# Phase `outputs`: the stores of `Y` to scratch move from the scalar queue to the sync queue, and the scalar engine's batch is reordered

A Trainium2 kernel in raw Bass, reviewed for correctness before it was run.

## The reference

~~~python
import math, functools
import jax, jax.numpy as jnp
from jax import lax
import numpy as np
D_MODEL = 1024
BATCH = 1
SEQ = 512
DEPTH = 2
DEC_BATCH = 8
DEC_SEQ = 1
PAST_LEN = 512
PAGE_SIZE = 128
N_A_LAYERS = DEPTH // 2
N_B_LAYERS = DEPTH - N_A_LAYERS
SSM_EXPAND = 2
SSM_WIDTH = SSM_EXPAND * D_MODEL
SSM_GROUP = 16
SSM_GROUPS = SSM_WIDTH // SSM_GROUP
SSM_STATE = 64
SSM_CHUNK = 128
DT_MIN = 0.001
DT_MAX = 0.1
HEAD_DIM = 64
N_HEADS = D_MODEL // HEAD_DIM
ATTN_WIDTH = N_HEADS * HEAD_DIM
DILATION_GROUPS = ((128, 1), (512, 4), (2048, 16))
N_GROUPS = len(DILATION_GROUPS)
MAX_WINDOW = max(w for w, _ in DILATION_GROUPS)
ALIBI_MAX_EXP = 8.0
RMS_EPS = 1e-6
NEG_INF = -1e30
kernel_name = 'yoco_s5_dilated_alibi_step'
def rms_norm(x, g):
    xf = x.astype(jnp.float32)
    y = xf * lax.rsqrt(jnp.mean(xf * xf, axis=-1, keepdims=True) + RMS_EPS)
    return (y * g.astype(jnp.float32)).astype(x.dtype)
def alibi_slopes():
    n = N_GROUPS * N_HEADS
    e = jnp.arange(1, n + 1, dtype=jnp.float32)
    return jnp.exp2(-ALIBI_MAX_EXP * e / n).reshape(N_GROUPS, N_HEADS)
def s5_discretize(lam_re, lam_im, log_dt, b_re, b_im):
    lam_re = lam_re.astype(jnp.float32)
    lam_im = lam_im.astype(jnp.float32)
    dt = jnp.exp(log_dt.astype(jnp.float32))[:, None]
    mag = jnp.exp(lam_re * dt)
    ab_re = mag * jnp.cos(lam_im * dt)
    ab_im = mag * jnp.sin(lam_im * dt)
    den = lam_re * lam_re + lam_im * lam_im
    num_re = ab_re - 1.0
    coef_re = (num_re * lam_re + ab_im * lam_im) / den
    coef_im = (ab_im * lam_re - num_re * lam_im) / den
    b_re = b_re.astype(jnp.float32)
    b_im = b_im.astype(jnp.float32)
    bb_re = coef_re[..., None] * b_re - coef_im[..., None] * b_im
    bb_im = coef_re[..., None] * b_im + coef_im[..., None] * b_re
    return ab_re, ab_im, bb_re, bb_im
def _complex_affine_combine(e1, e2):
    a1r, a1i, b1r, b1i = e1
    a2r, a2i, b2r, b2i = e2
    return (a2r * a1r - a2i * a1i,
            a2r * a1i + a2i * a1r,
            a2r * b1r - a2i * b1i + b2r,
            a2r * b1i + a2i * b1r + b2i)
def s5_scan(u, h0_re, h0_im, ab_re, ab_im, bb_re, bb_im, c_re, c_im):
    bsz, seq_len, _ = u.shape
    chunk = SSM_CHUNK if seq_len % SSM_CHUNK == 0 else seq_len
    n_chunks = seq_len // chunk
    ug = u.astype(jnp.float32).reshape(bsz, n_chunks, chunk, SSM_GROUPS, SSM_GROUP).transpose(1, 0, 2, 3, 4)
    a_re = jnp.broadcast_to(ab_re, (bsz, chunk) + ab_re.shape)
    a_im = jnp.broadcast_to(ab_im, (bsz, chunk) + ab_im.shape)
    def step(carry, u_blk):
        hr, hi = carry
        bu_r = jnp.einsum('bcgi,gpi->bcgp', u_blk, bb_re)
        bu_i = jnp.einsum('bcgi,gpi->bcgp', u_blk, bb_im)
        bu_r = bu_r.at[:, 0].add(ab_re * hr - ab_im * hi)
        bu_i = bu_i.at[:, 0].add(ab_re * hi + ab_im * hr)
        _, _, sr, si = lax.associative_scan(_complex_affine_combine, (a_re, a_im, bu_r, bu_i), axis=1)
        y = jnp.einsum('bcgp,gip->bcgi', sr, c_re) - jnp.einsum('bcgp,gip->bcgi', si, c_im)
        return (sr[:, -1], si[:, -1]), y
    (hr, hi), ys = lax.scan(step, (h0_re.astype(jnp.float32), h0_im.astype(jnp.float32)), ug)
    y = ys.transpose(1, 0, 2, 3, 4).reshape(bsz, seq_len, SSM_WIDTH)
    return y, hr, hi
def ssm_layer(x, h0_re, h0_im, norm_pre, w_in, lam_re, lam_im, log_dt, b_re, b_im,
              c_re, c_im, d_skip, w_glu, b_glu, w_out, norm_post):
    h = rms_norm(x, norm_pre)
    u, z = jnp.split(h @ w_in, 2, axis=-1)
    ab_re, ab_im, bb_re, bb_im = s5_discretize(lam_re, lam_im, log_dt, b_re, b_im)
    y, hr, hi = s5_scan(u, h0_re, h0_im, ab_re, ab_im, bb_re, bb_im,
                        c_re.astype(jnp.float32), c_im.astype(jnp.float32))
    y = (y + d_skip.astype(jnp.float32) * u.astype(jnp.float32)).astype(x.dtype)
    ga, gb = jnp.split(jax.nn.gelu(y) @ w_glu + b_glu, 2, axis=-1)
    y = ga * jax.nn.sigmoid(gb) * jax.nn.silu(z)
    out = y @ w_out
    return x + rms_norm(out, norm_post), hr, hi
def shared_kv(x, kv_norm, w_kv):
    bsz, seq_len, _ = x.shape
    kv = rms_norm(x, kv_norm) @ w_kv
    return kv.reshape(bsz, seq_len, 2, N_HEADS, HEAD_DIM)
def dilated_prompt_attn(q, slopes, n_strides, dilation, k, v):
    bsz, seq_len, nh, dh = q.shape
    n = seq_len // dilation
    qb_len = n_strides
    nb = -(-n // qb_len)
    n_pad = nb * qb_len
    rb = bsz * dilation
    def to_res(a):
        return a.reshape(bsz, n, dilation, nh, dh).transpose(0, 2, 1, 3, 4).reshape(rb, n, nh, dh).astype(jnp.float32)
    qr = jnp.pad(to_res(q), ((0, 0), (0, n_pad - n), (0, 0), (0, 0)))
    kr = jnp.pad(to_res(k), ((0, 0), (qb_len, n_pad - n), (0, 0), (0, 0)))
    vr = jnp.pad(to_res(v), ((0, 0), (qb_len, n_pad - n), (0, 0), (0, 0)))
    qb = qr.reshape(rb, nb, qb_len, nh, dh)
    def band(a):
        return jnp.concatenate([a[:, :n_pad].reshape(rb, nb, qb_len, nh, dh),
                                a[:, qb_len:].reshape(rb, nb, qb_len, nh, dh)], axis=2)
    kb, vb = band(kr), band(vr)
    scores = jnp.einsum('nbqhd,nbkhd->nbhqk', qb, kb) * (1.0 / math.sqrt(dh))
    qi = jnp.arange(qb_len)[:, None]
    kj = jnp.arange(2 * qb_len)[None, :]
    dist = qi + qb_len - kj
    key_idx = jnp.arange(nb)[:, None, None] * qb_len - qb_len + kj[None]
    mask = (dist >= 0) & (dist <= n_strides) & (key_idx >= 0)
    bias = -slopes.astype(jnp.float32)[:, None, None] * (dist * dilation).astype(jnp.float32)
    scores = jnp.where(mask[None, :, None], scores + bias[None, None], NEG_INF)
    lse = jax.nn.logsumexp(scores, axis=-1)
    p = jnp.exp(scores - lse[..., None])
    o = jnp.einsum('nbhqk,nbkhd->nbqhd', p, vb).reshape(rb, n_pad, nh, dh)[:, :n]
    o = o.reshape(bsz, dilation, n, nh, dh).transpose(0, 2, 1, 3, 4).reshape(bsz, seq_len, nh, dh)
    lse = lse.transpose(0, 1, 3, 2).reshape(rb, n_pad, nh)[:, :n]
    lse = lse.reshape(bsz, dilation, n, nh).transpose(0, 2, 1, 3).reshape(bsz, seq_len, nh)
    return o, lse
def dilated_sample_attn(q, slopes, n_strides, dilation, k_all, v_all, n_buf):
    _, t_new, _, dh = q.shape
    j = jnp.arange(n_strides + 1)
    rows = n_buf + jnp.arange(t_new)[:, None] - j[None, :] * dilation
    valid = rows >= 0
    rows_c = jnp.maximum(rows, 0)
    kg = k_all[:, rows_c].astype(jnp.float32)
    vg = v_all[:, rows_c].astype(jnp.float32)
    scores = jnp.einsum('bthd,btjhd->bhtj', q.astype(jnp.float32), kg) * (1.0 / math.sqrt(dh))
    scores = scores - slopes.astype(jnp.float32)[:, None, None] * (j * dilation).astype(jnp.float32)[None, None, :]
    scores = jnp.where(valid[None, None], scores, NEG_INF)
    lse = jax.nn.logsumexp(scores, axis=-1)
    p = jnp.exp(scores - lse[..., None])
    o = jnp.einsum('bhtj,btjhd->bthd', p, vg)
    return o, lse.transpose(0, 2, 1)
def dilated_mixer_layer(x, attn_fn, norm_pre, w_in, w_out, norm_post):
    bsz, seq_len, _ = x.shape
    h = rms_norm(x, norm_pre)
    proj = h @ w_in
    q = proj[..., :N_GROUPS * ATTN_WIDTH].reshape(bsz, seq_len, N_GROUPS, N_HEADS, HEAD_DIM)
    z = proj[..., N_GROUPS * ATTN_WIDTH:]
    slopes = alibi_slopes()
    outs, lses = [], []
    for g, (window, dilation) in enumerate(DILATION_GROUPS):
        o, lse = attn_fn(q[:, :, g], slopes[g], window // dilation, dilation)
        outs.append(o)
        lses.append(lse)
    wgt = jax.nn.softmax(jnp.stack(lses), axis=0)
    o = jnp.einsum('gblh,gblhd->blhd', wgt, jnp.stack(outs))
    o = o.reshape(bsz, seq_len, ATTN_WIDTH).astype(x.dtype) * jax.nn.silu(z)
    return x + rms_norm(o @ w_out, norm_post)
def trunk(x, h0_re, h0_im, kv_past, a_norm_pre, a_w_in, a_lam_re, a_lam_im, a_log_dt,
          a_b_re, a_b_im, a_c_re, a_c_im, a_d, a_w_glu, a_b_glu, a_w_out, a_norm_post,
          kv_norm, w_kv, b_norm_pre, b_w_in, b_w_out, b_norm_post):
    new_re, new_im = [], []
    attn_fn, kv_state = None, None
    for layer in range(DEPTH):
        if layer < N_A_LAYERS:
            x, hr, hi = ssm_layer(x, h0_re[layer], h0_im[layer], a_norm_pre[layer], a_w_in[layer],
                                  a_lam_re[layer], a_lam_im[layer], a_log_dt[layer], a_b_re[layer],
                                  a_b_im[layer], a_c_re[layer], a_c_im[layer], a_d[layer],
                                  a_w_glu[layer], a_b_glu[layer], a_w_out[layer], a_norm_post[layer])
            new_re.append(hr.astype(h0_re.dtype))
            new_im.append(hi.astype(h0_im.dtype))
            continue
        if layer == N_A_LAYERS:
            kv = shared_kv(x, kv_norm, w_kv)
            if kv_past is None:
                seq_len = x.shape[1]
                n_keep = min(MAX_WINDOW, seq_len)
                attn_fn = functools.partial(dilated_prompt_attn, k=kv[:, :, 0], v=kv[:, :, 1])
                kv_state = kv[:, seq_len - n_keep:]
            else:
                n_buf = kv_past.shape[1]
                kv_all = jnp.concatenate([kv_past.astype(kv.dtype), kv], axis=1)
                attn_fn = functools.partial(dilated_sample_attn, k_all=kv_all[:, :, 0],
                                            v_all=kv_all[:, :, 1], n_buf=n_buf)
                kv_state = kv_all[:, kv_all.shape[1] - n_buf:]
        lb = layer - N_A_LAYERS
        x = dilated_mixer_layer(x, attn_fn, b_norm_pre[lb], b_w_in[lb], b_w_out[lb], b_norm_post[lb])
    return x, jnp.stack(new_re), jnp.stack(new_im), kv_state
def setup_inputs(seed: int = 0) -> dict:
    key = jax.random.key(seed)
    ks = jax.random.split(key, 32)
    f32 = jnp.float32
    n_buf = min(MAX_WINDOW, PAST_LEN)
    nrm = lambda k, shape, s: jax.random.normal(k, shape, f32) * s
    lam_im = math.pi * jnp.arange(SSM_STATE, dtype=f32)
    return {
        'x_prompt': nrm(ks[0], (BATCH, SEQ, D_MODEL), 1.0),
        'x_sample': nrm(ks[1], (DEC_BATCH, DEC_SEQ, D_MODEL), 1.0),
        'state_s5_re': nrm(ks[2], (N_A_LAYERS, DEC_BATCH, SSM_GROUPS, SSM_STATE), 0.5),
        'state_s5_im': nrm(ks[3], (N_A_LAYERS, DEC_BATCH, SSM_GROUPS, SSM_STATE), 0.5),
        'cache_kv': nrm(ks[4], (DEC_BATCH, n_buf, 2, N_HEADS, HEAD_DIM), 1.0),
        'a_norm_pre': 1.0 + nrm(ks[5], (N_A_LAYERS, D_MODEL), 0.05),
        'a_w_in': nrm(ks[6], (N_A_LAYERS, D_MODEL, 2 * SSM_WIDTH), D_MODEL ** -0.5),
        'a_lam_re': -0.5 + nrm(ks[7], (N_A_LAYERS, SSM_GROUPS, SSM_STATE), 0.01),
        'a_lam_im': lam_im + nrm(ks[8], (N_A_LAYERS, SSM_GROUPS, SSM_STATE), 0.01),
        'a_log_dt': jax.random.uniform(ks[9], (N_A_LAYERS, SSM_GROUPS), f32, math.log(DT_MIN), math.log(DT_MAX)),
        'a_b_re': nrm(ks[10], (N_A_LAYERS, SSM_GROUPS, SSM_STATE, SSM_GROUP), (2 * SSM_GROUP) ** -0.5),
        'a_b_im': nrm(ks[11], (N_A_LAYERS, SSM_GROUPS, SSM_STATE, SSM_GROUP), (2 * SSM_GROUP) ** -0.5),
        'a_c_re': nrm(ks[12], (N_A_LAYERS, SSM_GROUPS, SSM_GROUP, SSM_STATE), SSM_STATE ** -0.5),
        'a_c_im': nrm(ks[13], (N_A_LAYERS, SSM_GROUPS, SSM_GROUP, SSM_STATE), SSM_STATE ** -0.5),
        'a_d': nrm(ks[14], (N_A_LAYERS, SSM_WIDTH), 1.0),
        'a_w_glu': nrm(ks[15], (N_A_LAYERS, SSM_WIDTH, 2 * SSM_WIDTH), SSM_WIDTH ** -0.5),
        'a_b_glu': nrm(ks[16], (N_A_LAYERS, 2 * SSM_WIDTH), 0.01),
        'a_w_out': nrm(ks[17], (N_A_LAYERS, SSM_WIDTH, D_MODEL), SSM_WIDTH ** -0.5),
        'a_norm_post': 1.0 + nrm(ks[18], (N_A_LAYERS, D_MODEL), 0.05),
        'kv_norm': 1.0 + nrm(ks[19], (D_MODEL,), 0.05),
        'w_kv': nrm(ks[20], (D_MODEL, 2 * ATTN_WIDTH), D_MODEL ** -0.5),
        'b_norm_pre': 1.0 + nrm(ks[21], (N_B_LAYERS, D_MODEL), 0.05),
        'b_w_in': nrm(ks[22], (N_B_LAYERS, D_MODEL, (N_GROUPS + 1) * ATTN_WIDTH), D_MODEL ** -0.5),
        'b_w_out': nrm(ks[23], (N_B_LAYERS, ATTN_WIDTH, D_MODEL), ATTN_WIDTH ** -0.5),
        'b_norm_post': 1.0 + nrm(ks[24], (N_B_LAYERS, D_MODEL), 0.05),
    }
def reference(x_prompt, x_sample, state_s5_re, state_s5_im, cache_kv, a_norm_pre, a_w_in,
              a_lam_re, a_lam_im, a_log_dt, a_b_re, a_b_im, a_c_re, a_c_im, a_d, a_w_glu,
              a_b_glu, a_w_out, a_norm_post, kv_norm, w_kv, b_norm_pre, b_w_in, b_w_out,
              b_norm_post):
    h0 = jnp.zeros((N_A_LAYERS, x_prompt.shape[0], SSM_GROUPS, SSM_STATE), x_prompt.dtype)
    y_prompt, p_re, p_im, p_kv = trunk(
        x_prompt, h0, h0, None, a_norm_pre, a_w_in, a_lam_re, a_lam_im, a_log_dt,
        a_b_re, a_b_im, a_c_re, a_c_im, a_d, a_w_glu, a_b_glu, a_w_out, a_norm_post,
        kv_norm, w_kv, b_norm_pre, b_w_in, b_w_out, b_norm_post)
    y_sample, s_re, s_im, s_kv = trunk(
        x_sample, state_s5_re, state_s5_im, cache_kv, a_norm_pre, a_w_in, a_lam_re, a_lam_im,
        a_log_dt, a_b_re, a_b_im, a_c_re, a_c_im, a_d, a_w_glu, a_b_glu, a_w_out, a_norm_post,
        kv_norm, w_kv, b_norm_pre, b_w_in, b_w_out, b_norm_post)
    return (y_prompt, y_sample, p_re, p_im, p_kv, s_re, s_im, s_kv)
_drawn_inputs = setup_inputs
def setup_inputs(seed=0):
    import zlib
    import numpy as np
    out = dict(_drawn_inputs(seed))
    spreads = {}
    factors = {'a_lam_re': 3.764, 'a_b_glu': 3.905}
    for name, (base, spread) in spreads.items():
        noise = np.random.default_rng([zlib.crc32(name.encode()), seed]).standard_normal(out[name].shape)
        drawn = base * np.exp(spread * noise) if base else spread * noise
        out[name] = __import__('jax').numpy.asarray(drawn.astype(out[name].dtype))
    for name, factor in factors.items():
        out[name] = (out[name] * factor).astype(out[name].dtype)
    return out
~~~

## The kernel before

This version passed the check below.

Parts that the change does not touch are left out, as marked.

~~~python
import math
from contextlib import ExitStack
import concourse.bass as bass
from concourse import mybir
F32 = mybir.dt.float32
F32R = mybir.dt.float32r
ALU = mybir.AluOpType
ACT = mybir.ActivationFunctionType
AX_X = mybir.AxisListType.X
P = 128
D = 1024
DT = D // P
W2 = 2048
WT = W2 // P
SEQ = 512
NS = 8
TOK = SEQ + NS
CUTS = ((0, 256), (256, TOK))
G = 128
NP = G // 2
CH = 16
ST = 64
L = 8
NC = SEQ // L
EPS = 1e-6
C_FIRST = NC + 1
C_LAST = C_FIRST + NS
YC = C_FIRST + NS
UC = C_LAST + NS
V_APRE, V_APOST, V_KV, V_BPRE, V_BPOST, V_D, V_BGLU = 0, 8, 16, 24, 32, 40, 56
NVEC = 88
N_HEADS = 16
HD = 64
SLOPE = [[2.0 ** (-8.0 * (g * N_HEADS + h + 1) / 48) for h in range(N_HEADS)] for g in range(3)]
# ... lines 35 to 46 left out
class Dense:
    def __init__(self, nc, mem, name, units, first):
        def sem(x):
            return nc.alloc_semaphore(f"{name}_{x}")
# ... lines 51 to 134 left out
def blocks(w):
    return w.rearrange("(k p) m -> p k m", p=P)
def cols(i, n=P):
    return bass.ds(i * n, n)
def paired(eng, start, end, body):
# ... lines 140 to 176 left out
def setup(nc, mem, ten, dram):
    R = mem.rest
    mem.XH, o = mem.at("XH", [P, C_LAST, 2, NP], R)
    mem.Ct, o = mem.at("Ct", [P, 2, NP, CH], o)
    mem.apow, o = mem.at("apow", [P, L + 1, 2, NP], o)
# ... lines 182 to 198 left out
    lrow, a = mem.at("lrow", [NP, 4, P], a)
    mem.ls, _ = mem.at("ls", [P, 4, NP], mem.p1_at + 4 * (2 * BG * UC + 2 * BP * 2 * P))
    acc, aux = mem.acc, mem.aux
    w_in = blocks(ten["a_w_in"][0, :, :])
    mem.u_proj = dn = Dense(nc, mem, "u_proj", 1, [w_in[:, :, cols(n)] for n in range(2)])
    with ExitStack() as ctx:
        def sem(x):
            return nc.alloc_semaphore(f"setup_{x}")
# ... lines 207 to 300 left out
        def _(v):
# ... lines 302 to 325 left out
            for ri in range(2):
                v.wait_ge(full, 14 + ri)
                v.tensor_copy(mem.XH[:, C_FIRST:C_LAST, ri, :], aux[2 + ri][:, :].rearrange("p (s c) -> p s c", s=NS))
class Norm:
    def __init__(self, nc, mem, name, at):
        def sem(x):
            return nc.alloc_semaphore(f"{name}_{x}")
# ... lines 333 to 398 left out
NB = 8
BG = G // NB
BP = BG // 2
def states(nc, mem, ten, dram):
    U = []
    o = mem.p1_at
    for s in range(2):
        t, o = mem.at(f"Ux{s}", [P, BG, UC], o)
        U.append(t)
    tab, o = mem.at("b_tab", [P, BP, 2, P], o)
# ... lines 409 to 425 left out
    with ExitStack() as ctx:
        def sem(x):
            return nc.alloc_semaphore(f"states_{x}")
# ... lines 429 to 441 left out
        def _(sp):
            def load(b):
                for i in range(2):
                    dn.load(sp, 2 * b + i, i, w[:, :, cols(2 * b + i)])
            def store_chunks(b, s, turn):
                sp.wait_ge(U_in[s], 160 * turn + 160)
                at = dram["u_chunks"][bass.ds(b, 1), :, :, :].rearrange("b p g n -> (b p) g n")
                sp.dma_start(at, U[s][:, :, 0:YC]).then_inc(chunks_stored[s], 16)
            def store_and_gather(b, s, turn):
                for i in range(2):
                    sp.wait_ge(u_copied, 2 * b + i + 1)
                    sp.dma_start(su[cols(2 * b + i), :], ust[i][:, :]).then_inc(u_stored, 16)
                sp.wait_ge(u_stored, 32 * b + 64)
                sp.wait_ge(x_full, 4 * b + 4)
                sp.wait_ge(chunks_stored[s], 16 * turn + 16)
                for j in range(L):
                    sp.dma_start(U[s][CH * j:CH * j + CH, :, 0:NC], su_p[j, :, cols(b, BG), :]).then_inc(U_in[s], 16)
                sp.dma_start(U[s][0:CH, :, C_FIRST:C_LAST], su_s[:, cols(b, BG), :]).then_inc(U_in[s], 16)
                sp.dma_start(U[s][P - CH:P, :, C_LAST:UC], su_s[:, cols(b, BG), :]).then_inc(U_in[s], 16)
            sp.sem_inc(u_stored, 32)
            for s in range(2):
# ... lines 463 to 512 left out
        def _(v):
# ... lines 514 to 571 left out
            def pairs(x, b):
                return x[:, cols(b, BP)]
            def build(b):
                def coef(z):
                    return mem.cb[:, :, z, cols(b, BP)].rearrange("p j c -> p c j").unsqueeze(3).broadcast_to([P, BP, L, CH])
                def inp(z):
                    return mem.Bt[:, z, cols(b, BP), :].unsqueeze(2).broadcast_to([P, BP, L, CH])
                for z in range(2):
                    v.wait_ge(mul_done, 6 * b + 3 * z + 1)
# ... lines 581 to 587 left out
                for e in range(2):
                    q = slice(64 * e, 64 * e + 64)
                    v.tensor_copy(cbd[q, :, 0, e, :], mem.Ct[q, 0, cols(b, BP), :])
                    ins = v.tensor_scalar(cbd[q, :, 1, e, :], mem.Ct[q, 1, cols(b, BP), :], -1.0, None, ALU.mult)
                ins.then_inc(tab_ready, 1)
            def copy_k(b):
                v.wait_ge(k_full, b + 1)
                v.tensor_copy(mem.Ksb[:, cols(b, BG), :], aux[2][:, 0:BG * CH].rearrange("p (g o) -> p g o", o=CH)).then_inc(k_free, 1)
            def copy_x(b):
                for r in range(4):
                    v.wait_ge(x_full, 4 * (b + 2) + r + 1)
                    x = aux[2 + r % 2][:, 0:4 * UC].rearrange("p (c z n) -> p c z n", c=2, z=2)
                    for z in range(2):
                        pair = bass.ds(b * BP + 2 * r, 2)
                        v.tensor_copy(mem.XH[:, 1:NC + 1, z, pair].rearrange("p n c -> p c n"), x[:, :, z, 0:NC])
                        ins = v.tensor_copy(mem.Xs[:, :, z, pair].rearrange("p n c -> p c n"), x[:, :, z, C_LAST:UC])
                    ins.then_inc(x_free, 1)
            build(0)
# ... lines 606 to 613 left out
        def _(pe):
# ... lines 615 to 646 left out
            def u_tiles(b):
                for i in range(2):
                    dn.tile(pe, 2 * b + i, i, b, mem.acth, mem.actl)
# ... lines 650 to 657 left out
            paired(pe, 2, NB, batch)
            inputs(NB - 1, 1, NB // 2 - 1)
def gate_and_scan(nc, mem, ten, dram):
    o = mem.p1_at
    zst = []
    for s in range(2):
        t, o = mem.at(f"z_out{s}", [P, TOK], o)
        zst.append(t)
    a8i, o = mem.at("a8_im_signed", [P, 2, NP], o)
    m1, o = mem.at("scan_m1", [P, 2, NP], o)
    m2, o = mem.at("scan_m2", [P, 2, NP], o)
    so, o = mem.at("state_out", [P, 2, NS + 1, NP], o)
    s1, o = mem.at("state_t1", [P, NS, NP], o)
    s2, o = mem.at("state_t2", [P, NS, NP], o)
    srow, o = mem.at("state_rows", [NP, 2, NS + 1, P], o)
    zer = mem.Bt
    aux = mem.aux
    w = blocks(ten["a_w_in"][0, :, :])
    kk = dram["k"].rearrange("i g (t o) -> i g t o", o=CH)
    with ExitStack() as ctx:
        def sem(x):
            return nc.alloc_semaphore(f"scan_{x}")
        dn = mem.z_proj
        z_copied, k_stored = sem("z_copied"), sem("k_stored")
        z_stored = [sem("z_stored0"), sem("z_stored1")]
        zeroed, step, fin, ended = sem("zeroed"), sem("step"), sem("final"), sem("states_ready")
        s_full, s_free, s_out = sem("rows_full"), sem("rows_moved"), sem("rows_stored")
        block = ctx.enter_context(nc.Block())
        @block.sync
        def _(sp):
            for s in range(2):
                sp.sem_inc(z_stored[s], 16)
            for j in range(L):
                sp.dma_start(kk[:, :, 14 - j, :], mem.Ksb[CH * j:CH * j + CH, :, :]).then_inc(k_stored, 16)
            sp.wait_ge(zeroed, 1)
            for t in range(7):
                sp.dma_start(kk[:, :, t, :], zer[0:CH, :, :, :].rearrange("p z c o -> p (z c) o")).then_inc(k_stored, 16)
            def store(m, i):
                sp.wait_ge(z_copied, m + 1)
                sp.dma_start(dram["z"][cols(m), :], zst[i][:, :]).then_inc(z_stored[i], 16)
            def tile(m, i, h):
                dn.load(sp, m, i, w[:, :, bass.ds(W2 + m * P, P)])
                store(m - 2, i)
            paired(sp, 2, WT, tile)
            for i in range(2):
                store(WT - 2 + i, i)
            sp.wait_ge(s_free, 5)
            for z, (pn, sn) in enumerate((("p_re", "s_re"), ("p_im", "s_im"))):
                sp.dma_start(ten[pn][0, 0, :, :].rearrange("(c e) p -> c (e p)", e=2), srow[:, z, 0, :]).then_inc(s_out, 16)
                sp.dma_start(ten[sn][0, :, :, :].rearrange("s (c e) p -> c s (e p)", e=2), srow[:, z, 1:NS + 1, :]).then_inc(s_out, 16)
            sp.wait_ge(s_out, 64)
            sp.wait_ge(k_stored, 16 * 15)
            for s in range(2):
                sp.wait_ge(z_stored[s], 16 * (WT // 2) + 16)
        @block.gpsimd
        def _(pool):
            pool.memset(zer[0:CH, :, :, :], 0.0).then_inc(zeroed, 1)
            paired(pool, 2, WT, lambda n, q, h: dn.split_lo(pool, n, q))
        @block.scalar
        def _(act):
            def silu(m, i, h):
                dn.wait_tile(act, m)
                act.wait_ge(z_stored[i], 16 * h + 16)
                act.activation(zst[i][:, :], columns(mem.acc[i]), ACT.Silu).then_inc(z_copied, 1)
                act.wait_ge(z_copied, m + 1)
                act.sem_inc(dn.acc_free[i], 1)
            def tile(m, i, h):
                silu(m - 2, i, h - 1)
                dn.split_hi(act, m, i, h)
            paired(act, 2, WT, tile)
            for i in range(2):
                silu(WT - 2 + i, i, WT // 2 - 1)
        @block.vector
        def _(v):
            a8 = mem.apow[:, L, 0, :].unsqueeze(1).broadcast_to([P, 2, NP])
            v.tensor_scalar(a8i[:, 0, :], mem.apow[:, L, 1, :], -1.0, None, ALU.mult)
            v.tensor_copy(a8i[:, 1, :], mem.apow[:, L, 1, :]).then_inc(step, 1)
            v.wait_ge(step, 1)
            with v.Fori(0, NC // 4) as h:
                for q in range(4):
                    c = 4 * h + q
                    was = mem.XH[:, bass.ds(c, 1), :, :].rearrange("p n z c -> p (n z) c")
                    now = mem.XH[:, bass.ds(c + 1, 1), :, :].rearrange("p n z c -> p (n z) c")
                    v.tensor_tensor(m1[:, :, :], was, a8, ALU.mult)
                    v.tensor_tensor(m2[:, 0, :], was[:, 1, :], a8i[:, 0, :], ALU.mult)
                    v.tensor_tensor(m2[:, 1, :], was[:, 0, :], a8i[:, 1, :], ALU.mult).then_inc(step, 1)
                    v.wait_ge(step, 3 * c + 2)
                    v.tensor_tensor(m1[:, :, :], m1[:, :, :], m2[:, :, :], ALU.add).then_inc(step, 1)
                    v.wait_ge(step, 3 * c + 3)
                    v.tensor_tensor(now, now, m1[:, :, :], ALU.add).then_inc(step, 1)
                    v.wait_ge(step, 3 * c + 4)
            count = [0]
            def link(ins):
                count[0] += 1
                ins.then_inc(fin, 1)
                v.wait_ge(fin, count[0])
            hr = mem.XH[:, C_FIRST:C_LAST, 0, :]
            hi = mem.XH[:, C_FIRST:C_LAST, 1, :]
            ar = mem.apow[:, 1, 0, :].unsqueeze(1).broadcast_to([P, NS, NP])
            ai = mem.apow[:, 1, 1, :].unsqueeze(1).broadcast_to([P, NS, NP])
            for z, (x, y, op) in enumerate(((hr, hi, ALU.subtract), (hi, hr, ALU.add))):
                v.tensor_copy(so[:, z, 0, :], mem.XH[:, NC, z, :])
                v.tensor_tensor(s1[:, :, :], x, ar, ALU.mult)
                link(v.tensor_tensor(s2[:, :, :], y, ai, ALU.mult))
                link(v.tensor_tensor(s1[:, :, :], s1[:, :, :], s2[:, :, :], op))
                link(v.tensor_tensor(so[:, z, 1:NS + 1, :], s1[:, :, :], mem.Xs[:, :, z, :], ALU.add))
            v.sem_inc(ended, 1)
            rows = srow[:, :, :, :].rearrange("p z s m -> p (z s) m")
            for r in range(5):
                n = min(4, 18 - 4 * r)
                v.wait_ge(s_full, r + 1)
                v.tensor_copy(rows[:, 4 * r:4 * r + n, :],
                              aux[r % 4][0:NP, 0:P * n].rearrange("p (s m) -> p s m", m=P)).then_inc(s_free, 1)
        @block.tensor
        def _(pe):
            dn.start(pe)
            paired(pe, 0, WT, lambda m, a, h: dn.tile(pe, m, a, h, mem.acth, mem.actl))
            pe.wait_ge(ended, 1)
            flat = so[:, :, :, :].rearrange("p z s c -> p (z s) c")
            for r in range(5):
                if r == 4:
                    pe.wait_ge(s_free, 1)
                for q in range(4 * r, min(4 * r + 4, 18)):
                    ins = nc.tensor.transpose(aux[r % 4][0:NP, P * (q % 4):P * (q % 4) + P], flat[:, q, :], mem.ident[:, :])
                ins.then_inc(s_full, 1)
def outputs(nc, mem, ten, dram):
    o = mem.p3_at
    T, U, C8, Y, hb, yt, ut = [], [], [], [], [], [], []
    for s in range(2):
        for name, shape, l in (("toeplitz", [P, BG, P], T), ("Uy", [P, BG, YC], U), ("Y", [P, BG, YC], Y),
                               ("h_spread", [P, 2, BP // 2, 2, YC], hb), ("y_in", [P, TOK], yt), ("u_in", [P, TOK], ut)):
            t, o = mem.at(f"{name}{s}", shape, o)
            l.append(t)
    o = mem.ring_at
    t1, o = mem.at("c_t1", [P, BP, L, CH], o)
    t2, o = mem.at("c_t2", [P, BP, L, CH], o)
    for s in range(2):
        t, o = mem.at(f"c_tab{s}", [P, BP, 2, P], o)
        C8.append(t)
    w_glu = blocks(ten["a_w_glu"][0, :, :])
    mem.glu = nxt = Dense(nc, mem, "glu", 2, [w_glu[:, 8 * n:8 * n + 8, W2:W2 + P] for n in range(2)])
    assert o <= mem.rest
    aux = mem.aux
    kk, su, sy = dram["k"], dram["u"], dram["y"]
    sy_p = sy[:, 0:SEQ].rearrange("(g i) (j c) -> j i g c", i=CH, j=L)
    sy_s = sy[:, SEQ:TOK].rearrange("(g i) s -> i g s", i=CH)
    with ExitStack() as ctx:
        def sem(x):
            return nc.alloc_semaphore(f"outputs_{x}")
        zeroed = sem("zeroed")
        T_in = [sem("T_in0"), sem("T_in1")]
        U_in = [sem("U_in0"), sem("U_in1")]
        y_full, y_copied = sem("y_full"), sem("y_copied")
        y_stored = [sem("y_stored0"), sem("y_stored1")]
        y_in, u_in = [sem("y_in0"), sem("y_in1")], [sem("u_in0"), sem("u_in1")]
        mul, tab, dense = sem("mul_done"), sem("tab_ready"), sem("h_dense")
        skip, gel, hi_r, lo_r = sem("skip_added"), sem("gelu_done"), sem("hi_ready"), sem("lo_ready")
        block = ctx.enter_context(nc.Block())
        @block.sync
        def _(sp):
            for s in range(2):
                sp.sem_inc(y_stored[s], 16)
            def load(b, s):
                sp.wait_ge(y_full, 2 * b + 2)
                for j in range(L):
                    sp.dma_start(T[s][CH * j:CH * j + CH, :, :], kk[:, cols(b, BG), CH * (7 - j):CH * (15 - j)]).then_inc(T_in[s], 16)
                u = dram["u_chunks"][bass.ds(b, 1), :, :, :].rearrange("b p g n -> (b p) g n")
                sp.dma_start(U[s][:, :, :], u).then_inc(U_in[s], 16)
            def fetch(b, s, turn):
                sp.wait_ge(y_stored[s], 144 * turn + 160)
                for i in range(2):
                    m = 2 * b + i
                    sp.wait_ge(lo_r, m + 1)
                    sp.dma_start(yt[i][:, :], sy[cols(m), :]).then_inc(y_in[i], 16)
                    sp.dma_start(ut[i][:, :], su[cols(m), :]).then_inc(u_in[i], 16)
            load(0, 0)
            load(1, 1)
            def batch(b, q, h):
                load(b, q)
                fetch(b - 2, q, h - 1)
            paired(sp, 2, NB, batch)
            sp.wait_ge(mul, 6 * NB + 1)
            nxt.load_first(sp)
            fetch(NB - 2, 0, NB // 2 - 1)
            fetch(NB - 1, 1, NB // 2 - 1)
            nxt.load_second(sp, [w_glu[:, 8 * n:8 * n + 8, 0:P] for n in range(2)])
        @block.gpsimd
        def _(pool):
            for s in range(2):
                pool.memset(hb[s][:, :, :, :, :], 0.0).then_inc(zeroed, 1)
            nxt.split_lo_first(pool)
        @block.tensor
        def _(pe):
            pe.sem_inc(y_full, 4)
            def batch(b, s, turn):
                pe.wait_ge(T_in[s], 128 * turn + 128)
                pe.wait_ge(U_in[s], 16 * turn + 16)
                pe.wait_ge(tab, b + 1)
                for r in range(2):
                    pe.wait_ge(dense, 2 * b + r + 1)
                    pe.wait_ge(y_copied, 4 * b + 2 * r + 2)
                    for c in range(4 * r, 4 * r + 4):
                        y = aux[2 * r + c % 4 // 2][:, 256 * (c % 2):256 * (c % 2) + 2 * YC]
                        for z in range(2):
                            nc.tensor.matmul(y, C8[s][:, c, z, :], hb[r][:, z, c % 4, :, :].rearrange("p e n -> p (e n)"),
                                             start=z == 0, stop=False)
                        for e in range(2):
                            ins = nc.tensor.matmul(y[:, YC * e:YC * e + YC], T[s][:, 2 * c + e, :], U[s][:, 2 * c + e, 0:YC],
                                                   start=False, stop=e == 1)
                    ins.then_inc(y_full, 1)
            paired(pe, 0, NB, batch)
            nxt.start(pe)
            nxt.early_tile(pe, mem.acth, mem.actl, lambda k: pe.wait_ge(lo_r, k + 3))
        @block.scalar
        def _(act):
            def copy_y(b, s, turn):
                act.wait_ge(y_stored[s], 144 * turn + 16)
                for r in range(2):
                    act.wait_ge(y_full, 2 * b + 5 + r)
                    for e in range(2):
                        first = 8 * r + 4 * e
                        act.activation(Y[s][:, first:first + 4, :].rearrange("p (c g) n -> p c (g n)", g=2),
                                       aux[2 * r + e][:, :].rearrange("p (c n) -> p c n", c=2)[:, :, 0:2 * YC],
                                       ACT.Copy).then_inc(y_copied, 1)
            def store_y(b, s):
                act.wait_ge(y_copied, 4 * b + 8)
                for j in range(L):
                    act.dma_start(sy_p[j, :, cols(b, BG), :], Y[s][CH * j:CH * j + CH, :, 0:NC]).then_inc(y_stored[s], 16)
                act.dma_start(sy_s[:, cols(b, BG), :], Y[s][0:CH, :, C_FIRST:C_LAST]).then_inc(y_stored[s], 16)
            def gelu(m, i):
                act.wait_ge(skip, m + 2)
                act.activation(yt[i][:, :], yt[i][:, :], ACT.Gelu_apprx_tanh).then_inc(gel, 1)
                act.wait_ge(gel, m + 1)
                act.activation(mem.acth[:, bass.ds(m, 1), :].rearrange("p o n -> p (o n)"), yt[i][:, :], ACT.Copy).then_inc(hi_r, 1)
            act.sem_inc(y_copied, 4)
            for b in range(2):
                copy_y(b, b, 0)
                store_y(b, b)
            def batch(b, q, h):
                copy_y(b, q, h)
                for i in range(2):
                    gelu(2 * b - 4 + i, i)
                store_y(b, q)
            paired(act, 2, NB, batch)
            act.wait_ge(y_full, 2 * NB + 4)
            nxt.split_hi_first(act)
            for m in range(WT - 4, WT):
                gelu(m, m % 2)
        @block.vector
        def _(v):
            v.sem_inc(lo_r, 2)
            v.sem_inc(skip, 1)
            v.sem_inc(mul, 1)
            v.wait_ge(zeroed, 2)
            def build(b, s):
                def power(z):
                    return mem.apow[:, 1:L + 1, z, cols(b, BP)].rearrange("p j c -> p c j").unsqueeze(3).broadcast_to([P, BP, L, CH])
                def c(z):
                    return mem.Ct[:, z, cols(b, BP), :].unsqueeze(2).broadcast_to([P, BP, L, CH])
                v.wait_ge(y_full, 2 * b + 2)
                for z in range(2):
                    v.wait_ge(mul, 6 * b + 3 * z + 1)
                    v.tensor_tensor(t1[:, :, :, :], c(z), power(0), ALU.mult).then_inc(mul, 1)
                    v.tensor_tensor(t2[:, :, :, :], c(1 - z), power(1), ALU.mult).then_inc(mul, 1)
                    v.wait_ge(mul, 6 * b + 3 * z + 3)
                    a, d = (x[:, :, :, :].rearrange("p c j i -> p c (j i)") for x in (t1, t2))
                    if z == 0:
                        v.tensor_tensor(C8[s][:, :, 0, :], a, d, ALU.subtract).then_inc(mul, 1)
                    else:
                        v.scalar_tensor_tensor(C8[s][:, :, 1, :], a, -1.0, d, ALU.mult, ALU.subtract).then_inc(mul, 1)
                v.wait_ge(mul, 6 * b + 7)
                v.sem_inc(tab, 1)
                for r in range(2):
                    v.wait_ge(y_full, 2 * b + r + 3)
                    pairs = bass.ds(b * BP + BP // 2 * r, BP // 2)
                    for z in range(2):
                        for e in range(2):
                            q = slice(64 * e, 64 * e + 64)
                            ins = v.tensor_copy(hb[r][q, z, :, e, :], mem.XH[q, 0:YC, z, pairs].rearrange("p n c -> p c n"))
                    ins.then_inc(dense, 1)
            def add_skip(m, i, turn):
                v.wait_ge(y_in[i], 16 * turn + 16)
                v.wait_ge(u_in[i], 16 * turn + 16)
                v.scalar_tensor_tensor(yt[i][:, :], ut[i][:, :], mem.vec[:, bass.ds(V_D + m, 1)], yt[i][:, :],
                                       ALU.mult, ALU.add).then_inc(skip, 1)
            def low(m, i):
                v.wait_ge(hi_r, m + 1)
                at = bass.ds(m, 1)
                v.tensor_tensor(mem.actl[:, at, :].rearrange("p o n -> p (o n)"), yt[i][:, :],
                                mem.acth[:, at, :].rearrange("p o n -> p (o n)").bitcast(F32), ALU.subtract).then_inc(lo_r, 1)
            build(0, 0)
            build(1, 1)
            def batch(b, q, h, first=False):
                if not first:
                    for i in range(2):
                        low(2 * b - 6 + i, i)
                build(b, q)
                for i in range(2):
                    add_skip(2 * b - 4 + i, i, b - 2)
            batch(2, 0, 1, True)
            paired(v, 3, NB, batch)
            for m in range(WT - 6, WT, 2):
                for i in range(2):
                    low(m + i, i)
                if m < WT - 2:
                    for i in range(2):
                        add_skip(m + 2 + i, i, m // 2 + 1)
def glu(nc, mem, ten, dram):
    o = mem.rest
    mem.yh, o = mem.at("y_hi", [P, WT, TOK], o, F32R)
    mem.yl, o = mem.at("y_lo", [P, WT, TOK], o, F32R)
    mem.glu_end = o
    sg, zt, yt = [], [], []
    for s in range(2):
        for name, l in (("sig", sg), ("z_in", zt), ("y_f32", yt)):
            t, o = mem.at(f"{name}{s}", [P, TOK], o)
            l.append(t)
    w = blocks(ten["a_w_glu"][0, :, :])
    with ExitStack() as ctx:
        def sem(x):
            return nc.alloc_semaphore(f"gate_{x}")
        dn = mem.glu
        w_out = blocks(ten["a_w_out"][0, :, :])
        mem.a_out = nxt = Dense(nc, mem, "a_out", 2, [w_out[:, 8 * n:8 * n + 8, 0:P] for n in range(2)])
        z_in = [sem("z_in0"), sem("z_in1")]
        sig, gated, prod = sem("sigmoid"), sem("gated"), sem("product")
        hi_r, lo_r = sem("hi_ready"), sem("lo_ready")
        block = ctx.enter_context(nc.Block())
        @block.sync
        def _(sp):
            def tile(i, s, h, have=0):
                for a in range(have, 2):
                    for u in range(2):
                        at = bass.ds((i + WT) * P - a * W2, P)
                        dn.load(sp, 4 * i + 2 * a + u, u, w[:, 8 * u:8 * u + 8, at])
                sp.wait_ge(prod, i + 1)
                sp.dma_start(zt[s][:, :], dram["z"][cols(i), :]).then_inc(z_in[s], 16)
            sp.sem_inc(prod, 2)
            tile(0, 0, 0, 2)
            paired(sp, 1, WT, tile)
            nxt.load_first(sp, dn, 4 * WT)
            nxt.load_second(sp, [w_out[:, 8 * n:8 * n + 8, P:2 * P] for n in range(2)])
        @block.gpsimd
        def _(pool):
            paired(pool, 2, 4 * WT, lambda n, q, h: dn.split_lo(pool, n, q))
            nxt.split_lo_first(pool)
        @block.tensor
        def _(pe):
            paired(pe, 1, 2 * WT, lambda m, a, h: dn.tile(pe, m, a, h, mem.acth, mem.actl))
            nxt.start(pe)
            pe.wait_ge(dn.acc_free[0], WT + 1)
            nxt.early_tile(pe, mem.yh, mem.yl, lambda k: pe.wait_ge(lo_r, k + 3))
        @block.scalar
        def _(act):
            def high(i, s):
                act.wait_ge(prod, i + 3)
                act.activation(mem.yh[:, bass.ds(i, 1), :].rearrange("p o n -> p (o n)"), yt[s][:, :], ACT.Copy).then_inc(hi_r, 1)
            def tile(i, s, h, first=False):
                if not first:
                    dn.split_hi(act, 4 * i, 0, 2 * i)
                    dn.split_hi(act, 4 * i + 1, 1, 2 * i)
                    high(i - 1, 1 - s)
                dn.split_hi(act, 4 * i + 2, 0, 2 * i + 1)
                dn.wait_tile(act, 2 * i)
                act.wait_ge(gated, i)
                act.activation(sg[s][:, :], columns(mem.acc[0]), ACT.Sigmoid,
                               bias=mem.vec[:, bass.ds(V_BGLU + WT + i, 1)]).then_inc(dn.acc_free[0], 1)
                dn.split_hi(act, 4 * i + 3, 1, 2 * i + 1)
            act.sem_inc(gated, 1)
            tile(0, 0, 0, True)
            paired(act, 1, WT, tile)
            high(WT - 1, 1)
            nxt.split_hi_first(act, dn, 4 * WT)
        @block.vector
        def _(v):
            def tile(i, s, h):
                dn.wait_tile(v, 2 * i + 1)
                v.wait_ge(dn.acc_free[0], i + 2)
                v.scalar_tensor_tensor(sg[s][:, :], columns(mem.acc[1]), mem.vec[:, bass.ds(V_BGLU + i, 1)],
                                       sg[s][:, :], ALU.add, ALU.mult).then_inc(dn.acc_free[1], 1)
                v.wait_ge(dn.acc_free[1], i + 2)
                v.sem_inc(gated, 1)
                v.wait_ge(z_in[s], 16 * h + 16)
                v.wait_ge(lo_r, i + 1)
                v.tensor_tensor(yt[s][:, :], sg[s][:, :], zt[s][:, :], ALU.mult).then_inc(prod, 1)
                v.wait_ge(hi_r, i + 1)
                at = bass.ds(i, 1)
                v.tensor_tensor(mem.yl[:, at, :].rearrange("p o n -> p (o n)"), yt[s][:, :],
                                mem.yh[:, at, :].rearrange("p o n -> p (o n)").bitcast(F32), ALU.subtract).then_inc(lo_r, 1)
            v.sem_inc(lo_r, 2)
            paired(v, 0, WT, tile)
def residual(nc, mem, name, dn, ten_w, units, xh, xl, gains, o_at, norm_at, natural=False, next_norm=None, nxt=None):
    ot, o = mem.at(f"{name}_o", [P, DT, TOK], o_at)
    w = blocks(ten_w)
    with ExitStack() as ctx:
        def sem(x):
            return nc.alloc_semaphore(f"{name}_{x}")
        nm = Norm(nc, mem, name + "_post", norm_at)
        added = sem("added")
        block = ctx.enter_context(nc.Block())
        @block.sync
        def _(sp):
            def tile(m, a, h):
                for u in range(units):
                    s = u if units == 2 else a
                    dn.load(sp, units * m + u, s, w[:, 8 * u:8 * u + 8, cols(m)])
            paired(sp, 2, DT, tile)
            if nxt:
                nxt.load_first(sp, dn, units * DT)
        @block.gpsimd
        def _(pool):
            paired(pool, 2, units * DT, lambda n, q, h: dn.split_lo(pool, n, q))
            if nxt:
                nxt.split_lo_first(pool)
        @block.scalar
        def _(act):
            def square(m, q, h):
                act.wait_ge(dn.acc_free[q], h + 2)
# ... lines 1076 to 1099 left out
        def _(pe):
# ... lines 1101 to 1103 left out
            def tile(m, a, h):
                dn.tile(pe, m, a, h, xh, xl)
                nm.add(pe, m - 1, 1 - a)
            if units == 1:
                dn.tile(pe, 0, 0, 0, xh, xl)
            dn.tile(pe, 1, 1, 0, xh, xl)
# ... lines 1110 to 1138 left out
def ssm_out(nc, mem, ten, dram):
    mem.kv_norm = Norm(nc, mem, "norm_kv", mem.glu_end + 6 * TOK * 4)
    wk = blocks(ten["w_kv"])
    mem.proj = Dense(nc, mem, "proj", 1, [wk[:, :, cols(n)] for n in range(2)])
    residual(nc, mem, "a_out", mem.a_out, ten["a_w_out"][0, :, :], 2, mem.yh, mem.yl, V_APOST, mem.acth_at, mem.glu_end,
             next_norm=mem.kv_norm, nxt=mem.proj)
def project(nc, mem, ten, dram):
# ... lines 1146 to 1158 left out
    with ExitStack() as ctx:
        def sem(x):
            return nc.alloc_semaphore(f"proj_{x}")
# ... lines 1162 to 1165 left out
        def _(sp):
            paired(sp, 2, 2 * DT, lambda m, s, h: dn.load(sp, m, s, wk[:, :, cols(m)]))
            paired(sp, 2 * DT, 6 * DT, lambda m, s, h: dn.load(sp, m, s, wb[:, :, bass.ds(m * P - 2 * D, P)]))
        @block.gpsimd
# ... lines 1170 to 1172 left out
        def _(pe):
            dn.start(pe)
            dn.first_tiles(pe, mem.acth[:, 0:DT, :], mem.actl[:, 0:DT, :], lambda k: pe.wait_ge(nm.act_lo, k + 1))
            paired(pe, 2, 2 * DT, lambda m, a, h: dn.tile(pe, m, a, h, mem.acth[:, 0:DT, :], mem.actl[:, 0:DT, :]))
            pe.wait_ge(nm.act_lo, 2 * DT)
            paired(pe, 2 * DT, 6 * DT, lambda m, a, h: dn.tile(pe, m, a, h, mem.acth[:, DT:, :], mem.actl[:, DT:, :]))
# ... lines 1179 to 1214 left out
def token_rows(nc, mem, ten, dram):
# ... lines 1216 to 1224 left out
    with ExitStack() as ctx:
        def sem(x):
            return nc.alloc_semaphore(f"rows_{x}")
# ... lines 1228 to 1288 left out
HALVES = ((0, 12), (12, N_HEADS))
def attention(nc, mem, ten, dram):
# ... lines 1291 to 1293 left out
    S, PT = [], []
# ... lines 1295 to 1312 left out
    with ExitStack() as ctx:
        def sem(x):
            return nc.alloc_semaphore(f"attn_{x}")
# ... lines 1316 to 1489 left out
NV = 4
KEYS = 2 * (P + 1) + 33
def decode_attention(nc, mem, ten, dram):
# ... lines 1493 to 1525 left out
    with ExitStack() as ctx:
        def sem(x):
            return nc.alloc_semaphore(f"decode_{x}")
# ... lines 1529 to 1689 left out
def gate_output(nc, mem, ten, dram):
# ... lines 1691 to 1696 left out
    w_out = blocks(ten["b_w_out"][0, :, :])
    mem.b_out = nxt = Dense(nc, mem, "b_out", 1, [w_out[:, :, cols(n)] for n in range(2)])
    with ExitStack() as ctx:
        def sem(x):
            return nc.alloc_semaphore(f"gate_o_{x}")
# ... lines 1702 to 1740 left out
def write_y(nc, mem, ten, dram):
# ... lines 1742 to 1744 left out
    with ExitStack() as ctx:
        def sem(x):
            return nc.alloc_semaphore(f"write_{x}")
# ... lines 1748 to 1785 left out
INS = ["x_prompt", "x_sample", "state_s5_re", "state_s5_im", "cache_kv", "a_norm_pre", "a_w_in", "a_lam_re",
       "a_lam_im", "a_log_dt", "a_b_re", "a_b_im", "a_c_re", "a_c_im", "a_d", "a_w_glu", "a_b_glu", "a_w_out",
       "a_norm_post", "kv_norm", "w_kv", "b_norm_pre", "b_w_in", "b_w_out", "b_norm_post"]
OUTS = [("y_prompt", (1, SEQ, D)), ("y_sample", (NS, 1, D)), ("p_re", (1, 1, G, ST)), ("p_im", (1, 1, G, ST)),
        ("p_kv", (1, SEQ, 2, N_HEADS, HD)), ("s_re", (1, NS, G, ST)), ("s_im", (1, NS, G, ST)),
        ("s_kv", (NS, SEQ, 2, N_HEADS, HD))]
def trunk(nc, ten, phases=99):
    mem = plan(nc)
    dram = {
        "u": nc.dram_tensor("scratch_u", (W2, TOK), F32, kind="Internal").ap(),
        "y": nc.dram_tensor("scratch_y", (W2, TOK), F32, kind="Internal").ap(),
        "z": nc.dram_tensor("scratch_z", (W2, TOK), F32, kind="Internal").ap(),
        "u_chunks": nc.dram_tensor("scratch_u_chunks", (NB, P, BG, YC), F32, kind="Internal").ap(),
        "q": nc.dram_tensor("scratch_q", (NS, 2, 3, D), F32, kind="Internal").ap(),
        "k": nc.dram_tensor("scratch_k", (CH, G, 15 * CH), F32, kind="Internal").ap(),
    }
    with ExitStack() as ctx:
        mem.acc = [ctx.enter_context(nc.psum_tensor(f"acc{a}", [P, 1024], F32)) for a in range(2)]
        mem.aux = [ctx.enter_context(nc.psum_tensor(f"aux{a}", [P, 512], F32)) for a in range(4)]
        mem.cache_moved = nc.alloc_semaphore("cache_moved")
# ... lines 1806 to 1812 left out
def constants(np):
# ... lines 1814 to 1823 left out
    d_slopes = np.tile((np.array(SLOPE, np.float64) * steps).T, (NS, 1))
    pick = (n[:, None] // N_HEADS == np.arange(NS)[None, :]).astype(np.float32)
    return np.concatenate(tabs + [slopes, row, d_slopes, pick], axis=1).astype(np.float32)
def kernel(**inputs):
# ... lines 1828 to 1832 left out
    for name in INS:
        a = np.ascontiguousarray(inputs[name])
        arrays[name] = a
        ten[name] = nc.dram_tensor(name, a.shape, mybir.dt.from_np(a.dtype), kind="ExternalInput").ap()
    arrays["constants"] = constants(np)
    ten["constants"] = nc.dram_tensor("constants", arrays["constants"].shape, F32, kind="ExternalInput").ap()
    for name, shape in OUTS:
        ten[name] = nc.dram_tensor(name, shape, F32, kind="ExternalOutput").ap()
# ... lines 1841 to 1844 left out
~~~

## The change

The nine DMAs per batch that write `Y` to `scratch_y` are issued by the sync engine instead of the scalar engine, so the scalar sequencer no longer spends issue time on them. On the sync queue the store of a batch trails the loads by one trip: `store_y(0, 0)` precedes the loop and each trip issues `store_y(b - 1, 1 - q)`. On the scalar engine the two `gelu` calls of the earlier batch now come before `copy_y` of the current one.

~~~diff
--- before.py
+++ after.py
@@ -829,13 +829,20 @@
                     m = 2 * b + i
                     sp.wait_ge(lo_r, m + 1)
                     sp.dma_start(yt[i][:, :], sy[cols(m), :]).then_inc(y_in[i], 16)
                     sp.dma_start(ut[i][:, :], su[cols(m), :]).then_inc(u_in[i], 16)
+            def store_y(b, s):
+                sp.wait_ge(y_copied, 4 * b + 8)
+                for j in range(L):
+                    sp.dma_start(sy_p[j, :, cols(b, BG), :], Y[s][CH * j:CH * j + CH, :, 0:NC]).then_inc(y_stored[s], 16)
+                sp.dma_start(sy_s[:, cols(b, BG), :], Y[s][0:CH, :, C_FIRST:C_LAST]).then_inc(y_stored[s], 16)
             load(0, 0)
             load(1, 1)
+            store_y(0, 0)
             def batch(b, q, h):
                 load(b, q)
                 fetch(b - 2, q, h - 1)
+                store_y(b - 1, 1 - q)
             paired(sp, 2, NB, batch)
             sp.wait_ge(mul, 6 * NB + 1)
             nxt.load_first(sp)
             fetch(NB - 2, 0, NB // 2 - 1)
@@ -878,27 +885,20 @@
                         first = 8 * r + 4 * e
                         act.activation(Y[s][:, first:first + 4, :].rearrange("p (c g) n -> p c (g n)", g=2),
                                        aux[2 * r + e][:, :].rearrange("p (c n) -> p c n", c=2)[:, :, 0:2 * YC],
                                        ACT.Copy).then_inc(y_copied, 1)
-            def store_y(b, s):
-                act.wait_ge(y_copied, 4 * b + 8)
-                for j in range(L):
-                    act.dma_start(sy_p[j, :, cols(b, BG), :], Y[s][CH * j:CH * j + CH, :, 0:NC]).then_inc(y_stored[s], 16)
-                act.dma_start(sy_s[:, cols(b, BG), :], Y[s][0:CH, :, C_FIRST:C_LAST]).then_inc(y_stored[s], 16)
             def gelu(m, i):
                 act.wait_ge(skip, m + 2)
                 act.activation(yt[i][:, :], yt[i][:, :], ACT.Gelu_apprx_tanh).then_inc(gel, 1)
                 act.wait_ge(gel, m + 1)
                 act.activation(mem.acth[:, bass.ds(m, 1), :].rearrange("p o n -> p (o n)"), yt[i][:, :], ACT.Copy).then_inc(hi_r, 1)
             act.sem_inc(y_copied, 4)
             for b in range(2):
                 copy_y(b, b, 0)
-                store_y(b, b)
             def batch(b, q, h):
-                copy_y(b, q, h)
                 for i in range(2):
                     gelu(2 * b - 4 + i, i)
-                store_y(b, q)
+                copy_y(b, q, h)
             paired(act, 2, NB, batch)
             act.wait_ge(y_full, 2 * NB + 4)
             nxt.split_hi_first(act)
             for m in range(WT - 4, WT):
~~~

## The check

The check is the build for the chip, then a run in the instruction-level simulator with its race detector on. The run must end, and the outputs must be finite and agree with the reference within bounds. The ways it can end:

A. it passes
B. a data race: two accesses to the same memory (SBUF, PSUM or DRAM) that nothing orders, a PSUM bank conflict among them
C. a semaphore race: a wait that different increments can meet, or an increment or clear that is not ordered with a wait and can change what the wait sees
D. deadlock or hang: instructions wait on each other for ever, whether the build finds the cycle, the simulator stops, or the run times out
E. NaN or inf turns up in an output or on the way
F. wrong values: finite, but they differ from the reference by more than the check allows
G. a read of memory that was never written or still holds another tile's data, or an access out of bounds
H. the build refuses the kernel: no space, an operand or instruction that the hardware rules do not allow, or a check of the builder such as low-precision accumulation
I. the chip stops the program with an error

## The review, before the run

**Coverage of the moved stores (least trusted).** Previously the scalar engine called `store_y` for b = 0 and 1 in its prologue, then in `paired(act, 2, NB, batch)` for 2 to 7. That made eight stores, four per slot.

Now the sync engine calls `store_y(0, 0)`, and `store_y(b - 1, 1 - q)` for b = 2..7, which covers batches 1..6. After `paired(sp, 2, NB, batch)` come `sp.wait_ge(mul, 6 * NB + 1)`, `nxt.load_first(sp)`, `fetch(NB - 2, 0, NB // 2 - 1)`, `fetch(NB - 1, 1, NB // 2 - 1)` and `nxt.load_second`. No call stores batch 7, and the scalar engine no longer has `store_y` at all.

**`y_stored` counts.** Each slot starts at 16 and gains 9 × 16 = 144 per store.
- Slot 0 has stores 0, 2, 4, 6, so it ends at 16 + 576 = 592. `fetch(6, 0, 3)` waits for 144·3 + 160 = 592 and passes.
- Slot 1 has stores 1, 3, 5, so it ends at 16 + 432 = 448. `copy_y(7, 1, 3)` waits for 144·3 + 16 = 448 and passes. `fetch(7, 1, 3)` waits for 592, and nothing left in the program raises the semaphore above 448.

The sync engine therefore stops in the last `fetch`. Vector then waits in `add_skip(14, 0, 7)` for `y_in[0]` at 128, which stays at 112. Scalar waits in `gelu(14, 0)` for `skip` at 16. The tensor engine's `early_tile` waits on `lo_r` for the final tiles. The block cannot end.

**Is anything stuck or wrong earlier?**
- Start: `store_y(0, 0)` waits for `y_copied` ≥ 8, which is the initial 4 plus four copies of batch 0. Those copies need only `load(0, 0)` and the table, both already available.
- Trip b = 2: `fetch(0)` needs `y_stored[0]` ≥ 160, given by store 0. `store_y(1, 1)` needs `y_copied` ≥ 12, given by the scalar prologue.
- Scalar with `gelu` first: `gelu(0)` needs `add_skip(0)`, which follows `build(2)`. That build waits for `y_full` up to 8, which is batch 1 on the tensor engine, and batch 1 needs `y_copied` ≤ 8 only. No cycle through `copy_y(2)`.
- Trip b = 3: `fetch(1)` needs `lo_r` ≥ 3 and 4 from `low(0)` and `low(1)`, which follow `gelu`. `store_y(2, 0)` needs `copy_y(2)`, one scalar trip earlier. The pattern repeats through b = 7.
- `load(b)` needs `y_full` ≥ 2b + 2, which is batch b − 2 complete. That depends on no later store on the sync queue.
- Tail before the stop: the tensor engine's batch 7 needs `y_copied` up to 32, reached by `copy_y(6)`. `mul` reaches 1 + 48 = 49, and scalar's wait for `y_full` ≥ 20 is met.

**Races.** `Y[s]` is written by scalar after `act.wait_ge(y_stored[s], 144 * turn + 16)` and read by DMA after `sp.wait_ge(y_copied, 4 * b + 8)`. Both directions are ordered although the issuer changed. The rows of `scratch_y` are read only after the full count on `y_stored`. As the Trainium skill's page "DMA: Bandwidth & Descriptors" says, only the completed increment shows the data landed, and the fetches wait for that total.

`yt` and `ut` keep the same `lo_r` guard. The PSUM banks `aux` keep the `y_full`/`y_copied` handshake. Stores of one slot never overlap, since the next `copy_y` on that slot waits for the previous nine.

**Shapes and build.** The access patterns are unchanged. `b - 1` is an expression of the same kind as the `b - 2` already passed to `fetch`, and `1 - q` selects the other slot. These stores neither cast nor accumulate, so the sync queue can issue them.

**Numerics.** No arithmetic changes.

Chances: A 2%, B 1%, C 1%, D 94%, E 0.5%, F 0.5%, G 0.5%, H 0.5%, I 0%.
Forecast: D

## The result

The version deadlocked.

~~~text
DeadlockException: Deadlock detected!
simulate(): machine quiescent with 33 timeline(s) still parked — deadlock:
  core 0 I-3184: parked on SemWait { wait: SyncWait { sync_type: semaphore, id: 116, ant_name: Some("outputs_y_stored1"), wait_mode: sem_ge_imm, wait_value: Some(592), wait_reg: None }, receive_overhead_ns: 0 }
  core 0 I-3433: parked on DeviceAcquire { device: Engine { engine: PE, component: WAIT_STAGE }, role: OTHER, parts: DeviceParts { mask: 65535, mode: 0 } }
  core 0 I-3433: parked on SemWait { wait: SyncWait { sync_type: semaphore, id: 127, ant_name: Some("outputs_lo_ready"), wait_mode: sem_ge_imm, wait_value: Some(17), wait_reg: None }, receive_overhead_ns: 29 }
  core 0 I-3434: parked on DeviceAcquire { device: Engine { engine: PE, component: WAIT_STAGE }, role: OTHER, parts: DeviceParts { mask: 65535, mode: 0 } }
  core 0 I-3435: parked on DeviceAcquire { device: Engine { engine: PE, component: WAIT_STAGE }, role: OTHER, parts: DeviceParts { mask: 65535, mode: 0 } }
  core 0 I-3436: parked on DeviceAcquire { device: Engine { engine: PE, component: WAIT_STAGE }, role: OTHER, parts: DeviceParts { mask: 65535, mode: 0 } }
  core 0 I-3437: parked on DeviceAcquire { device: Engine { engine: PE, component: WAIT_STAGE }, role: OTHER, parts: DeviceParts { mask: 65535, mode: 0 } }
  core 0 I-3438: parked on DeviceAcquire { device: Engine { engine: PE, component: WAIT_STAGE }, role: OTHER, parts: DeviceParts { mask: 65535, mode: 0 } }
  core 0 I-3440: parked on DeviceAcquire { device: Engine { engine: PE, component: WAIT_STAGE }, role: OTHER, parts: DeviceParts { mask: 65535, mode: 0 } }
  core 0 I-3441: parked on DeviceAcquire { device: Engine { engine: PE, component: WAIT_STAGE }, role: OTHER, parts: DeviceParts { mask: 65535, mode: 0 } }
  core 0 I-3574: parked on SemWait { wait: SyncWait { sync_type: semaphore, id: 124, ant_name: Some("outputs_skip_added"), wait_mode: sem_ge_imm, wait_value: Some(16), wait_reg: None }, receive_overhead_ns: 8 }
  core 0 I-3576: parked on DeviceAcquire { device: Engine { engine: Activation, component: WAIT_STAGE }, role: OTHER, parts: DeviceParts { mask: 65535, mode: 0 } }
  core 0 I-3578: parked on DeviceAcquire { device: Engine { engine: Activation, component: WAIT_STAGE }, role: OTHER, parts: DeviceParts { mask: 65535, mode: 0 } }
  core 0 I-3580: parked on DeviceAcquire { device: Engi
~~~

## The repair

A later version passed the same check. Against the failing version:

~~~diff
--- before.py
+++ after.py
@@ -840,18 +840,19 @@
             store_y(0, 0)
             def batch(b, q, h):
                 load(b, q)
                 fetch(b - 2, q, h - 1)
                 store_y(b - 1, 1 - q)
             paired(sp, 2, NB, batch)
             sp.wait_ge(mul, 6 * NB + 1)
             nxt.load_first(sp)
             fetch(NB - 2, 0, NB // 2 - 1)
+            store_y(NB - 1, 1)
             fetch(NB - 1, 1, NB // 2 - 1)
             nxt.load_second(sp, [w_glu[:, 8 * n:8 * n + 8, 0:P] for n in range(2)])
         @block.gpsimd
         def _(pool):
             for s in range(2):
                 pool.memset(hb[s][:, :, :, :, :], 0.0).then_inc(zeroed, 1)
             nxt.split_lo_first(pool)
         @block.tensor
         def _(pe):
~~~

## Why

**The fault.** The change moves `store_y` from the scalar engine to the sync engine and loses one of its eight calls. Before, scalar stored batches 0 and 1 in its prologue and batches 2 to 7 in `paired(act, 2, NB, batch)`.

After, sync runs `store_y(0, 0)` and then, in `paired(sp, 2, NB, batch)`, `store_y(b - 1, 1 - q)`. With b from 2 to 7 this covers batches 1 to 6. The loop now trails by one batch, and the tail after it has no call for batch 7.

**The arithmetic.** Each `y_stored[s]` starts at 16 and gains nine increments of 16, that is 144, per store.
- Slot 0 receives batches 0, 2, 4 and 6 and ends at 16 + 576 = 592. `fetch(NB - 2, 0, NB // 2 - 1)` waits for 144·3 + 160 = 592 and passes.
- Slot 1 receives batches 1, 3 and 5 and ends at 16 + 432 = 448. `fetch(NB - 1, 1, NB // 2 - 1)` also waits for 592.

**Order of events.** The waiter is the last `fetch` in the sync tail. The increments it needs should come from a store of batch 7 issued before it, and no engine has such a store. This is a wait without a producer, not a cycle. The message shows the wait: `outputs_y_stored1` parked at `wait_value: Some(592)`. In this phase only that call asks slot 1 for 592.

The other waits follow from it.
- `y_in[0]` has had seven loads and stands at 112, so vector's `add_skip(14, 0, 7)`, which wants 128, cannot run.
- `skip` stands at 1 + 14 = 15, and scalar's `gelu(14, 0)` waits for 16. This is the printed `outputs_skip_added` at 16.
- `lo_r` stands at 2 + 14 = 16, and `early_tile` at k = 14 waits for 17. This is the printed `outputs_lo_ready` at 17.

The lines parked on `DeviceAcquire` for PE and Activation are on the `WAIT_STAGE` of those two engines, whose semaphore waits are the two just named.

**The repair.** One line, `store_y(NB - 1, 1)`, is added between the two tail fetches. Its own wait is `sp.wait_ge(y_copied, 4 * b + 8)`, which is 36 for batch 7. `y_copied` reaches 4 + 8·4 = 36 with `copy_y(7, 1, 3)`. That copy comes in scalar's last loop trip, before the tail `gelu` calls, so it does not depend on the blocked fetch. The nine DMAs then raise slot 1 to 592.

The line cures the fault. Without it the rows of `scratch_y` for batch 7, 1792 to 2047, were never stored. Lowering the wait to 448 would only have let the fetch read those unwritten rows (not run).

The repair diff leaves the new queue, the trailing store in the loop and the order of `gelu` before `copy_y` as they were, and the repaired version passed. None of these is a fault in itself.

**Not settled.** The printed message is cut off among 33 parked timelines. Vector's wait on `y_in[0]` is therefore derived from the code and not seen. The position of the added store is not shown to be the only one that works, and no run shows whether the move saves time.

## On a chip

Yes. The semaphore stays at 448 on hardware as well, so the sync queue would wait for ever; the Trainium skill's page "Debugging Trainium Hangs" lists an unsatisfiable set of semaphore waits among the causes of a kernel hang. This rests on the counts in the code and on that page; no chip run is shown.

## The review in hindsight

The review was right, and its first section decided it. It listed the batches that the moved calls cover, "which covers batches 1..6", and then read the sync tail line by line and found that "No call stores batch 7".

It turned this into final counts of 592 for slot 0 and 448 for slot 1 against the two tail waits. It also predicted the follow-on stop "Scalar waits in `gelu(14, 0)` for `skip` at 16". The tool printed both 592 on `outputs_y_stored1` and 16 on `outputs_skip_added`.

The section on whether anything is stuck or wrong earlier mattered too. The new order of `gelu` before `copy_y` could have stopped the block sooner, and the review closed that with counts of `y_full` and `y_copied`. The repaired version keeps that order and passed, which confirms it. One small gap changes nothing: the first copies need more than "only `load(0, 0)` and the table", since the tensor engine also waits for `dense`, which `build(0, 0)` raises without any store.

## What to carry to other kernels

When a call moves from one engine's loop to another's and its index shifts from `b` to `b - 1`, list the batches covered by prologue, loop and tail, and compare the list with the old one. A loop that trails by one batch needs one call before it or one after it at each end that the shift uncovers. For each semaphore, add up all increments per slot to the end of the phase and compare the total with the largest wait; here 448 against 592 showed the hang without a run.
